# A change to a kernel

A Trainium2 kernel in raw Bass for eight cores. Each change is traced through the code before it is run; then its result is given, and at the end why.

## The inputs

From the reference program:

~~~python
D_MODEL = 4096
BATCH = 4
SEQ = 4096
DEPTH = 1
CHUNK = 64
N_META = 16
Q_BLOCK = 128
NEG_INF = -1e30
RMS_EPS = 1e-6
MIX_WIDTH = D_MODEL
DIFF_WIDTH = MIX_WIDTH // 2
MLA_WIDTH = MIX_WIDTH - DIFF_WIDTH
DIFF_HEAD_DIM = 128
DIFF_V_DIM = 2 * DIFF_HEAD_DIM
DIFF_HEADS = DIFF_WIDTH // DIFF_V_DIM
DIFF_QK_WIDTH = DIFF_HEADS * 2 * DIFF_HEAD_DIM
MLA_NOPE = 128
MLA_ROPE = 64
MLA_V_DIM = 128
MLA_HEADS = MLA_WIDTH // MLA_V_DIM
Q_LORA = 1536
KV_LORA = 512
ROPE_THETA = 10000.0
IN_SIZES = (DIFF_QK_WIDTH, DIFF_QK_WIDTH, DIFF_WIDTH, DIFF_WIDTH,
            Q_LORA, KV_LORA, MLA_ROPE, MLA_WIDTH)
IN_WIDTH = sum(IN_SIZES)
kernel_name = 'hybrid_diffattn_mla_meta_chunk_causal'
def setup_inputs(seed: int = 0) -> dict:
    key = jax.random.key(seed)
    ks = jax.random.split(key, 16)
    f32 = jnp.float32
    nrm = lambda k, shape, s: jax.random.normal(k, shape, f32) * s
    gain = lambda k, shape: 1.0 + 0.02 * jax.random.normal(k, shape, f32)
    return {
        'x': nrm(ks[0], (BATCH, SEQ, D_MODEL), 1.0),
        'meta_tokens': nrm(ks[1], (N_META, D_MODEL), 1.0),
        'norm_pre': gain(ks[2], (DEPTH, D_MODEL)),
        'w_in': nrm(ks[3], (DEPTH, D_MODEL, IN_WIDTH), D_MODEL ** -0.5),
        'diff_lambda_q1': nrm(ks[4], (DEPTH, DIFF_HEAD_DIM), 0.1),
        'diff_lambda_k1': nrm(ks[5], (DEPTH, DIFF_HEAD_DIM), 0.1),
        'diff_lambda_q2': nrm(ks[6], (DEPTH, DIFF_HEAD_DIM), 0.1),
        'diff_lambda_k2': nrm(ks[7], (DEPTH, DIFF_HEAD_DIM), 0.1),
        'diff_subln': gain(ks[8], (DEPTH, DIFF_V_DIM)),
        'mla_norm_q': gain(ks[9], (DEPTH, Q_LORA)),
        'mla_norm_kv': gain(ks[10], (DEPTH, KV_LORA)),
        'w_uq': nrm(ks[11], (DEPTH, Q_LORA, MLA_HEADS * (MLA_NOPE + MLA_ROPE)), Q_LORA ** -0.5),
        'w_ukv': nrm(ks[12], (DEPTH, KV_LORA, MLA_HEADS * (MLA_NOPE + MLA_V_DIM)), KV_LORA ** -0.5),
        'w_out': nrm(ks[13], (DEPTH, MIX_WIDTH, D_MODEL), MIX_WIDTH ** -0.5),
        'norm_post': gain(ks[14], (DEPTH, D_MODEL)),
    }
~~~

## The kernel

This version passes the check below. Parts that the changes do not touch are left out, as marked.

~~~python
from contextlib import ExitStack
import numpy as np
import concourse.bass as bass
import concourse.mybir as mybir
from concourse.bass_utils import run_bass_kernel_spmd
F32 = mybir.dt.float32
BF16 = mybir.dt.bfloat16
AF = mybir.ActivationFunctionType
ALU = mybir.AluOpType
AX = mybir.AxisListType
ENGS = ['pe', 'act', 'dve', 'pool', 'sp']
SEM_CAP = 12000
DEBUG = False
class T:
    __slots__ = ('name', 'w', 'r')
    def __init__(self, name=''):
        self.name = name
        self.w = None
        self.r = []
class Op:
    __slots__ = ('eng', 'fn', 'raw', 'oth', 'dma', 'key', 'sig', 'sem', 'val', 'name')
class Prog:
# ... lines 23 to 27 left out
    def add(self, eng, fn, reads=(), writes=(), dma=0, key=None, name='', ports=()):
        op = Op()
        op.eng, op.fn, op.dma, op.key, op.sig, op.name = eng, fn, dma, key, False, name
        op.sem = None
        op.val = 0
        raw, oth = set(), set()
        for t in reads:
            if t.w is not None:
                raw.add(t.w)
        for t in writes:
            if t.w is not None:
                oth.add(t.w)
            for r in t.r:
                oth.add(r)
        for t in reads:
            if not dma:
                t.r = [r for r in t.r if r.dma or r.eng != eng]
            t.r.append(op)
        for t in writes:
            t.w = op
            t.r = []
        for t in ports:
            if t.w is not None and t.w.eng != eng:
                oth.add(t.w)
            t.w = op
        raw.discard(op)
        oth.discard(op)
        op.raw, op.oth = raw, oth
        self.ops[eng].append(op)
        if dma:
            assert key is not None
            self.all_dma.append(op)
        else:
            self.last[eng] = op
        return op
    def barrier(self):
        deps = set(self.all_dma)
        for e in ENGS:
            if self.last[e] is not None:
# ... lines 67 to 75 left out
    def _needed(self, op):
        out = []
        for d in op.raw:
            if d.fn is None:
# ... lines 80 to 83 left out
        for d in op.oth:
            if d.fn is None:
# ... lines 86 to 90 left out
    def emit(self, stack):
        nc = self.nc
        need = {}
        for e in ENGS:
            for op in self.ops[e]:
                nd = self._needed(op)
                need[id(op)] = nd
# ... lines 98 to 100 left out
        def newsem(tag):
            nsem[0] += 1
            return stack.enter_context(nc.semaphore(f"s{nsem[0]}_{tag}"))
        keystate = {}
        for e in ENGS:
            cur = None
            cnt = 0
            for op in self.ops[e]:
                if op.fn is None:
                    continue
                if op.dma:
                    st = keystate.get(op.key)
                    if st is None or st[1] + 16 * op.dma > SEM_CAP:
# ... lines 114 to 118 left out
                elif op.sig:
                    if cur is None or cnt + 1 > SEM_CAP:
# ... lines 121 to 125 left out
        handles = {'pe': 'tensor', 'act': 'scalar', 'dve': 'vector', 'pool': 'gpsimd', 'sp': 'sync'}
        with nc.Block() as block:
            for e in ENGS:
                ops = self.ops[e]
                def body(eng, ops=ops):
                    waited = {}
                    for op in ops:
                        w = {}
                        for d in need[id(op)]:
# ... lines 135 to 141 left out
                        if op.fn is None:
# ... lines 143 to 150 left out
                        elif op.sig:
                            assert ins is not None, op.name
                            ins.then_inc(op.sem, 1)
                getattr(block, handles[e])(body)
class Arena:
# ... lines 156 to 161 left out
    def alloc(self, free_shape, dtype, name=''):
# ... lines 163 to 173 left out
        elif len(free_shape) == 3:
# ... lines 175 to 179 left out
    def at(self, lo, free_shape, dtype):
# ... lines 181 to 184 left out
        t = T()
        for a, b, o in self.recs:
            if a < lo + nbytes and lo < b:
                t.r += [r for r in list(o.r) + [o.w] if r is not None and r not in t.r]
        self.recs.append((lo, lo + nbytes, t))
        self.place[id(t)] = (lo, (nbytes + 63) // 64 * 64)
        return ap, t
    def flat(self, t, dtype):
        lo, n = self.place[id(t)]
# ... lines 194 to 202 left out
def heir(*olds):
    t = T()
    for o in olds:
        t.r += list(o.r) + ([o.w] if o.w is not None else [])
# ... lines 207 to 217 left out
NTOK = 4112
NOWN = 2048
INW = 12352
C_DQ, C_DK, C_DV, C_DG, C_CQ, C_CKV, C_KR, C_MG = 0, 2048, 4096, 6144, 8192, 9728, 10240, 10304
EPS = 1e-6
# ... lines 223 to 228 left out
def build_nc():
# ... lines 230 to 235 left out
    xT = din("xT", [8, 128, 32, 512])
# ... lines 237 to 243 left out
    gpre_d = din("gpre", [128, 32])
    gcq_d = din("gcq", [128, 12])
    gckv_d = din("gckv", [128, 4])
    gsub_d = din("gsub", [1, 256])
    gpost_d = din("gpost", [1, D])
    lam4_d = din("lam4", [4, 128])
    ident_d = din("ident", [128, 128])
    cosk_d = din("cosk", [128, NTOK])
    sink_d = din("sink", [128, NTOK])
# ... lines 253 to 267 left out
    MIX = dscr("MIX", [16, 128, 4096], BF16)
    CK = dscr("CK", [4, 128, NTOK], BF16)
    CQ = dscr("CQ", [12, 128, NOWN], BF16)
    UT = dscr("UT", [4, 128, 32, 512], BF16)
    RP = dscr("RP", [4, 512], F32)
    WOB = nc.dram_tensor("WOB", [16, 128, 8192], BF16, kind="Internal").ap()
    stack = ExitStack()
    with stack:
        arena_t = stack.enter_context(nc.sbuf_tensor("arena", [128, ARENA_BYTES // 4], F32))
        ps_t = stack.enter_context(nc.psum_tensor("ps", [128, 4096], F32))
        P = Prog(nc)
        bank = [ps_t[:, i * 512:(i + 1) * 512] for i in range(8)]
        Tb = [T(f"bank{i}") for i in range(8)]
        dram_T = {}
        def DT(*key):
            t = dram_T.get(key)
            if t is None:
                t = T(str(key))
                dram_T[key] = t
            return t
        A = Arena(arena_t[:], ARENA_BYTES)
        identf = A.alloc([128], F32)
        identb = A.alloc([128], BF16)
        onesb = A.alloc([128], BF16)
        onesf = A.alloc([128], F32)
        gpre = A.alloc([32], F32)
        gcq = A.alloc([12], F32)
        gckv = A.alloc([4], F32)
        gsubB = A.alloc([256], F32)
        lams = A.alloc([8], F32)
        epsc = A.alloc([1], F32)
# ... lines 299 to 315 stand in the diff
            identb=identb, onesb=onesb, Tc=Tc, neglam=neglam, Tlam=Tlam,
            abias_d=abias_d, b2d_d=b2d_d,
            QD=QD, KD=KD, VD=VD, GD=GD, QN=QN, QR=QR, KN=KN, KR=KR, VM=VM, GM=GM, MIX=MIX, w_out=w_out, WOB=WOB))
        cC['main'](const_base, left, keep)
        P.barrier()
        P.emit(stack)
        print("semaphores used:", P.nsem, "ops:", {e: len(P.ops[e]) for e in ENGS})
    return nc
def stage_a(nc, P, A, bank, Tb, DT, c):
# ... lines 325 to 331 stand in the diff
    umo = A.off
    uTm = A.alloc([32, 16], BF16)
    TuTm = T()
    so = A.off
    slab_raw = [A.alloc([8192], BF16, 'slab') for _ in range(3)]
    Tslab = [T() for _ in range(3)]
    ro = A.off
    Rpre = A.alloc([2064], F32)
    TRp = [T() for _ in range(5)]
    rtok = A.alloc([33], F32)
    Trt = [[T() for _ in range(5)] for _ in range(2)]
    xfp = [(A.alloc([512], F32), T()) for _ in range(6)]
    fp = Rot(xfp[0:3])
    acc = A.alloc([512], F32)
    Tacc = T()
    stb = Rot([(A.alloc([512], BF16), T()) for _ in range(4)])
    print("stage A arena bytes", A.off)
    mmb = Rot([0, 1, 2, 3, 4, 5, 6])
    SSB = 7
    sqb = [None]
    def lam_of():
        lamt, Tlt = fp.next()
        lamw, Tlw = fp.next()
        lams, Tlam = c['lams'], c['Tlam']
# ... lines 356 to 361 stand in the diff
            P.add('dve', lambda e, i=i: e.reduce_sum(out=lams[:, i:i + 1], in_=lw4[:, i, :], axis=AX.X), reads=[Tlw], writes=[Tlam])
            P.add('act', lambda e, i=i: e.activation(out=lams[:, 2 + i:3 + i], in_=lams[:, i:i + 1], func=AF.Exp), reads=[Tlam], writes=[Tlam])
        P.add('dve', lambda e: e.tensor_sub(out=lams[:, 4:5], in0=lams[:, 3:4], in1=lams[:, 2:3]), reads=[Tlam], writes=[Tlam])
        P.add('dve', lambda e: e.tensor_scalar_add(out=lams[:, 5:6], in0=lams[:, 4:5], scalar1=-0.2), reads=[Tlam], writes=[Tlam])
    def store(dst, src, srcT, dstTs):
        P.add('sp', lambda e: e.dma_start(out=dst, in_=src), reads=[srcT], writes=dstTs, dma=1, key=('st', id(srcT)))
    def rsqrt(dst, src, inv, rT, wT):
        P.add('act', lambda e: e.activation(out=dst, in_=src, func=AF.Ln, bias=epsc[:, 0:1], scale=inv), reads=rT + [Tc], writes=[wT])
        P.add('act', lambda e: e.activation(out=dst, in_=dst, func=AF.Exp, scale=-0.5), reads=[wT], writes=[wT])
    def rtok_of(phase, t, nblk, n, row, Trow):
        b = mmb.next()
        for i in range(nblk):
            nt = min(128, n)
            P.add('pe', lambda e, i=i, nt=nt: e.matmul(bank[b][0:nt, i:i + 1], lhsT=row[:, 128 * i:128 * i + nt], rhs=identf[:, 0:1], start=True, stop=True),
                  reads=[Trow, Tc], writes=[Tb[b]])
        c0 = 16 * phase + 4 * t if t < 4 else 32
        nt = min(128, n)
        P.add('dve', lambda e: e.tensor_copy(out=rtok[0:nt, c0:c0 + nblk], in_=bank[b][0:nt, 0:nblk]), reads=[Tb[b]], writes=[Trt[phase][t]])
    def prep(phase, t, bufs, lead, q):
        mt = 2 * t + phase
        xr = Rot(bufs)
        held = []
        sm, Tsm = (Rpre[:, 512 * t:512 * t + 512], TRp[t]) if phase == 0 else (acc, Tacc)
        def load(k):
            xa, Txa = xr.next()
            P.add(q, lambda e: e.dma_start(out=xa, in_=xT[mt][:, k, :]), writes=[Txa], dma=1, key=('x', id(Txa)))
# ... lines 388 to 408 stand in the diff
        P.add('pe', lambda e: e.matmul(bank[SSB], lhsT=onesf, rhs=row, start=True, stop=True), reads=[Trow, Tc], writes=[Tb[SSB]])
        rsqrt(row, bank[SSB], 1.0 / D, [Tb[SSB]], Trow)
        for _ in range(3):
            yield
        rtok_of(phase, t, 4, 512, row, Trow)
        if phase == 1:
            P.add('sp', lambda e: e.dma_start(out=RP[t:t + 1, :], in_=row[0:1, :]), reads=[Trow], writes=[DT('RP', t)], dma=1, key='rp')
        yield
    def idle(n):
        for _ in range(n):
            yield
    def load_meta():
# ... lines 421 to 427 stand in the diff
            yield
        P.add('pe', lambda e: e.matmul(bank[SSB][:, 0:16], lhsT=onesf, rhs=Rpre[:, 2048:2064], start=True, stop=True), reads=[TRp[4], Tc], writes=[Tb[SSB]])
        rsqrt(Rpre[:, 2048:2064], bank[SSB][:, 0:16], 1.0 / D, [Tb[SSB]], TRp[4])
        for _ in range(6):
            yield
        rtok_of(0, 4, 1, 16, Rpre[:, 2048:2064], TRp[4])
        yield
    bg = [None]
    early = [None]
    after = [None]
    def tick():
        if bg[0] is not None:
            if next(bg[0], 'end') == 'end':
                bg[0] = None
    phase_ = [0]
    ticks_at = {15}
    def tile_of(t):
        ph = phase_[0]
        if t == 4:
            return dict(n=16, u=lambda k: uTm[:, k, :], Tu=lambda k: TuTm, R=Rpre[:, 2048:2064], TR=TRp[4], g0=0, rc=32, blks=[(0, 16)], Trt=Trt[0][4])
        return dict(n=512, u=lambda k: uT[:, t, k, :], Tu=lambda k: TuT[t][k], R=Rpre[:, 512 * t:512 * t + 512], TR=TRp[t], g0=16 + 1024 * t + 512 * ph, own0=512 * t,
                    rc=16 * ph + 4 * t, blks=[(128 * i, 128) for i in range(4)], Trt=Trt[ph][t])
    def mm_fm(ti, wv, Tw, col):
        b = mmb.next()
        n = ti['n']
        for k in range(32):
            P.add('pe', lambda e, k=k: e.matmul(bank[b][:, 0:n], lhsT=wv[:, k, col:col + 128], rhs=ti['u'](k), start=(k == 0), stop=(k == 31)),
                  reads=[Tw, ti['Tu'](k)], writes=[Tb[b]])
            if k in ticks_at:
                tick()
        return b
    def evac_scaled(b, ti, dst, dTs):
        n = ti['n']
        sb, Tsb = stb.next()
        P.add('dve', lambda e: e.tensor_tensor(out=sb[:, 0:n], in0=bank[b][:, 0:n], in1=ti['R'], op=ALU.mult), reads=[Tb[b], ti['TR']], writes=[Tsb])
        store(dst, sb[:, 0:n], Tsb, dTs)
    def job_fm(dst_fn):
        def run(t, buf, Tw):
            ti = tile_of(t)
            wv = buf.rearrange("p (k n) -> p k n", k=32)
            for blk in range(2):
                b = mm_fm(ti, wv, Tw, 128 * blk)
                if early[0] is not None and blk == 0:
                    next(early[0], None)
                dst, dTs = dst_fn(blk, ti)
                evac_scaled(b, ti, dst, dTs)
                tick()
        return run
    krt = []
    def kr_tables(ti):
        n, g0 = ti['n'], ti['g0']
        ck, Tck = fp.next()
        sk, Tsk = fp.next()
        P.add('sp', lambda e: e.dma_start(out=ck[:, 0:n], in_=c['cosk_d'][:, g0:g0 + n]), writes=[Tck], dma=1, key=('x', id(Tck)))
        P.add('sp', lambda e: e.dma_start(out=sk[:, 0:n], in_=c['sink_d'][:, g0:g0 + n]), writes=[Tsk], dma=1, key=('x', id(Tsk)))
        krt.append((ck, Tck, sk, Tsk))
    def job_kr(t, buf, Tw):
        ti = tile_of(t)
        n, g0 = ti['n'], ti['g0']
        wv = buf[:, 0:4096].rearrange("p (k n) -> p k n", k=32)
        b = mm_fm(ti, wv, Tw, 0)
        if not krt:
            kr_tables(ti)
        ck, Tck, sk, Tsk = krt.pop(0)
        if t < (4 if phase_[0] == 0 else 3):
            kr_tables(tile_of(t + 1))
        P.add('dve', lambda e: e.tensor_tensor(out=ck[:, 0:n], in0=ck[:, 0:n], in1=ti['R'], op=ALU.mult), reads=[Tck, ti['TR']], writes=[Tck])
        P.add('dve', lambda e: e.tensor_tensor(out=sk[:, 0:n], in0=sk[:, 0:n], in1=ti['R'], op=ALU.mult), reads=[Tsk, ti['TR']], writes=[Tsk])
        rotate(b, n, ck, Tck, sk, Tsk, KR[:, g0:g0 + n], [DT('KR', g0)])
        tick()
    def rotate(b, n, ck, Tck, sk, Tsk, dst, dTs, t1=None, Tt1=None):
        t2, Tt2 = fp.next()
        for q in range(4):
            s0, d0 = 32 * q, 32 * (q ^ 1)
            P.add('dve', lambda e, s0=s0, d0=d0: e.tensor_tensor(out=t2[d0:d0 + 32, 0:n], in0=bank[b][s0:s0 + 32, 0:n], in1=sk[s0:s0 + 32, 0:n], op=ALU.mult), reads=[Tb[b], Tsk], writes=[Tt2])
        if t1 is None:
            t1, Tt1 = ck, Tck
        P.add('dve', lambda e: e.tensor_tensor(out=t1[:, 0:n], in0=bank[b][:, 0:n], in1=ck[:, 0:n], op=ALU.mult), reads=[Tb[b], Tck], writes=[Tt1])
        sb, Tsb = stb.next()
        P.add('dve', lambda e: e.tensor_tensor(out=sb[:, 0:n], in0=t1[:, 0:n], in1=t2[:, 0:n], op=ALU.add), reads=[Tt1, Tt2], writes=[Tsb])
        store(dst, sb[:, 0:n], Tsb, dTs)
    def job_tm(kind, sl):
        def run(t, buf, Tw):
            ti = tile_of(t)
            wv = buf.rearrange("p (k n) -> p k n", k=32)
            for bi, (c0, nt) in enumerate(ti['blks']):
                b = mmb.next()
                for k in range(32):
                    P.add('pe', lambda e, k=k, c0=c0, nt=nt, b=b: e.matmul(bank[b][0:nt, 0:256], lhsT=ti['u'](k)[:, c0:c0 + nt], rhs=wv[:, k, :], start=(k == 0), stop=(k == 31)),
                          reads=[Tw, ti['Tu'](k)], writes=[Tb[b]])
                rc = ti['rc'] + bi
                if kind == 'v':
                    sb, Tsb = stb.next()
                    P.add('act', lambda e, nt=nt, rc=rc, sb=sb, b=b: e.activation(out=sb[0:nt, 0:256], in_=bank[b][0:nt, 0:256], func=AF.Copy, scale=rtok[0:nt, rc:rc + 1]),
                          reads=[Tb[b], ti['Trt']], writes=[Tsb])
                    g0 = ti['g0'] + c0
                    store(VD[g0:g0 + nt, sl * 256:(sl + 1) * 256], sb[0:nt, 0:256], Tsb, [DT('VD', g0, sl)])
                else:
                    sf, Tsf = fp.next()
# ... lines 527 to 533 stand in the diff
                if bi % 2 == 1 or nt < 128:
                    tick()
        return run
    def slabs_of(kv_only):
        out = []
        for sl in range(2):
            out.append(('w', C_CKV + 256 * sl, job_fm(lambda blk, ti, sl=sl: (CK[2 * sl + blk][:, ti['g0']:ti['g0'] + ti['n']], [DT('CK', ti['g0'], 2 * sl + blk)]))))
        for sl in range(8):
            out.append(('w', C_DK + 256 * sl, job_fm(lambda blk, ti, sl=sl: (KD[2 * sl + blk][:, ti['g0']:ti['g0'] + ti['n']], [DT('KD', ti['g0'], sl, blk)]))))
        for sl in range(8):
            out.append(('w', C_DV + 256 * sl, job_tm('v', sl)))
        out.insert(15, ('kr', 0, job_kr))
        if not kv_only:
            for sl in range(6):
                out.append(('w', C_CQ + 256 * sl, job_fm(lambda blk, ti, sl=sl: (CQ[2 * sl + blk][:, ti['own0']:ti['own0'] + 512], [DT('CQ', ti['own0'], 2 * sl + blk)]))))
# ... lines 549 to 558 left out
    def load_upto(n):
        while len(loaded) < min(n, len(every)):
            i = len(loaded)
            kind, c0, _ = every[i]
            buf, Tw = slab_raw[i % 3], Tslab[i % 3]
            if kind == 'kr':
                P.add('pool', lambda e, buf=buf: [e.dma_start(out=buf[:, 0:4096], in_=w_kr)], writes=[Tw], dma=1, key=('w', i % 3))
            else:
                P.add('pool', lambda e, buf=buf, c0=c0: [e.dma_start(out=buf[:, 2048 * j:2048 * j + 2048], in_=w_in[SLAB_OF[c0]][:, 2048 * j:2048 * j + 2048]) for j in range(4)],
                      reads=[after[0]] if after[0] is not None else [], writes=[Tw], dma=4, key=('w', i % 3))
            loaded.append((buf, Tw))
    def run_slab(i, t):
        buf, Tw = loaded[i]
        every[i][2](t, buf, Tw)
    nX = len(X)
# ... lines 574 to 598 stand in the diff
    bg[0] = chain(*[g for t in range(4) for g in (prep(1, t, xfp[3:6], 2, 'sp'), idle(5), stats(1, t))])
    for i in range(3, nX - 2):
        load_upto(i + 3)
        if every[i][0] == 'kr':
            while bg[0] is not None:
                tick()
            fp.items = xfp
        for t in range(5):
            run_slab(i, t)
    load_upto(nX + 1)
    while bg[0] is not None:
        tick()
    for t in [4, 0, 1, 2, 3]:
        for i in (nX - 2, nX - 1):
            run_slab(i, t)
        if t < 4:
            for j in range(4):
                P.add('sp', lambda e, t=t, j=j: e.dma_start(out=uT[:, t, 8 * j:8 * j + 8, :], in_=UT[t][:, 8 * j:8 * j + 8, :]), reads=[DT('UT', t, k) for k in range(8 * j, 8 * j + 8)],
                      writes=TuT[t][8 * j:8 * j + 8], dma=1, key=('ut', t, j))
            P.add('sp', lambda e, t=t: e.dma_start(out=Rpre[:, 512 * t:512 * t + 512], in_=RP[t:t + 1, :].partition_broadcast(128)), reads=[DT('RP', t)], writes=[TRp[t]], dma=1, key=('rpl', t))
    phase_[0] = 1
    fp.items = xfp
    nE = len(every)
    for i in range(nX, nE - 2):
        load_upto(i + 3)
        for t in range(4):
            run_slab(i, t)
    load_upto(nE)
# ... lines 627 to 633 left out
    Traw = [heir(Tkv) for _ in range(2)]
    Tnrm = [heir(Tkv) for _ in range(2)]
# ... lines 636 to 641 left out
    def load_raw(raw_, Traw_, n, src, srcTs):
        P.add('sp', lambda e: e.dma_start(out=raw_[:, :, 0:n], in_=src), reads=srcTs, writes=[Traw_], dma=1, key=('raw', id(Traw_)))
    def norm_tile(raw_, Traw_, nrm_, Tnrm_, KC_, n, gain, inv, next_load):
        sq, Tsq = None, None
        for k in range(KC_ + 1):
            if k > 0:
                P.add('pe', lambda e, k=k, sq=sq: e.matmul(bank[SSB][:, 0:n], lhsT=onesb, rhs=sq[:, 0:n], start=(k == 1), stop=(k == KC_)), reads=[Tsq, Tc], writes=[Tb[SSB]])
# ... lines 649 to 652 left out
        rsqrt(acc[:, 0:n], bank[SSB][:, 0:n], inv, [Tb[SSB]], Tacc)
        yield
        yield
        for k in range(KC_):
            P.add('dve', lambda e, k=k: e.scalar_tensor_tensor(out=nrm_[:, k, 0:n], in0=raw_[:, k, 0:n], scalar=gain[:, k:k + 1], in1=acc[:, 0:n], op0=ALU.mult, op1=ALU.mult),
                  reads=[Traw_, Tacc, Tc], writes=[Tnrm_])
# ... lines 659 to 662 left out
    def kv_load(j):
        if j < len(kvt):
            g0, n = kvt[j]
            load_raw(raw[j % 2], Traw[j % 2], n, CK[:, :, g0:g0 + n].rearrange("c p t -> p c t"), [DT('CK', g0, k) for k in range(4)])
    def kv_prep(j):
        g0, n = kvt[j]
        return norm_tile(raw[j % 2], Traw[j % 2], nrm[j % 2], Tnrm[j % 2], 4, n, gckv, 1.0 / 512, lambda: kv_load(j + 2))
    kv_load(0)
    kv_load(1)
    wkv, Twkv = uT[:, 0].rearrange("p k t -> p (k t)").rearrange("p (k n) -> p k n", k=4), heir()
    uflat = uT.rearrange("p a k t -> p (a k t)")
    wq = uflat[:, 16384:16384 + 36864].rearrange("p (k n) -> p k n", k=12)
    Twq = []
    def load_wq(rT):
        j = len(Twq) // 3
        lo = 16384 + 9216 * j
        t = heir(*[x for a in range(lo // 16384, (lo + 9215) // 16384 + 1) for x in TuT[a]])
        Twq.extend([t] * 3)
        P.add('pool', lambda e: e.dma_start(out=wq[:, 3 * j:3 * j + 3, :], in_=w_uq[:, 9216 * j:9216 * j + 9216].rearrange("p (k n) -> p k n", k=3)), reads=rT, writes=[t], dma=1, key=('wq', j))
    for t in range(4):
        if t == 1:
            bg[0] = kv_prep(0)
        for i in (nE - 2, nE - 1):
            run_slab(i, t)
        if t == 0:
            Twkv = heir(*TuT[0])
            P.add('pool', lambda e: [e.dma_start(out=wkv[:, k, :], in_=w_ukv[:, 4096 * k:4096 * k + 4096]) for k in range(4)], writes=[Twkv], dma=4, key='wkv')
        elif t == 1:
            load_wq([])
    while bg[0] is not None:
# ... lines 693 to 695 left out
    def q_load(t):
        if t < 4:
            load_raw(qraw[t % 2], Tqraw[t % 2], 512, CQ[:, :, 512 * t:512 * t + 512].rearrange("c p t -> p c t"), [DT('CQ', 512 * t, k) for k in range(12)])
# ... lines 699 to 703 left out
    Tqnrm = [heir(*TuT[3]) for _ in range(2)]
    def q_prep(t):
        return norm_tile(qraw[t % 2], Tqraw[t % 2], qnrm[t % 2], Tqnrm[t % 2], 12, 512, gcq, 1.0 / 1536, lambda: q_load(t + 2))
    for j, (g0, n) in enumerate(kvt):
        bg[0] = kv_prep(j + 1) if j + 1 < len(kvt) else q_prep(0)
# ... lines 709 to 713 left out
        def kn(h, cn=cn, Tcn=Tcn, n=n, g0=g0):
# ... lines 715 to 718 left out
            sb, Tsb = stb.next()
            P.add('dve', lambda e: e.tensor_copy(out=sb[:, 0:n], in_=bank[b][:, 0:n]), reads=[Tb[b]], writes=[Tsb])
            store(KN[h][:, g0:g0 + n], sb[:, 0:n], Tsb, [DT('KN', h, g0)])
            tick()
        def vm(c0, g, cn=cn, Tcn=Tcn, n=n, g0=g0):
# ... lines 724 to 728 left out
            sb, Tsb = stb.next()
            P.add('act', lambda e: e.activation(out=sb[0:nt, :], in_=bank[b][0:nt, :], func=AF.Copy), reads=[Tb[b]], writes=[Tsb])
            store(VM[g0 + c0:g0 + c0 + nt, 512 * g:512 * g + 512], sb[0:nt, :], Tsb, [DT('VM', g0 + c0, g)])
# ... lines 732 to 737 left out
        while bg[0] is not None:
            tick()
    for t in range(4):
        if t < 3:
            bg[0] = q_prep(t + 1)
# ... lines 743 to 745 left out
        for h in range(16):
# ... lines 747 to 750 left out
            sb, Tsb = stb.next()
            P.add('act', lambda e, b=b, sb=sb: e.activation(out=sb, in_=bank[b], func=AF.Copy), reads=[Tb[b]], writes=[Tsb])
            store(QN[h][:, 512 * t:512 * t + 512], sb, Tsb, [DT('QN', h, t)])
            tick()
            if h % 2 == 1:
                pair = h // 2
                if pair == 0:
                    P.add('sp', lambda e, t=t: e.dma_start(out=cq_, in_=c['cosq_d'][:, 512 * t:512 * t + 512]), writes=[Tcq_], dma=1, key='cq')
                    P.add('sp', lambda e, t=t: e.dma_start(out=sq_, in_=c['sinq_d'][:, 512 * t:512 * t + 512]), writes=[Tsq_], dma=1, key='sq')
# ... lines 760 to 765 left out
        while bg[0] is not None:
# ... lines 767 to 774 left out
    A.note(umo, 1024, TuTm)
    A.note(so + 16384 * free[0], 16384, *Traw, *Tnrm)
    A.note(ro, A.off - ro, *[t for _, t in sqb[0].items], *[t for _, t in ropeq], *TRp, *Trt[0], *Trt[1], *[t for _, t in xfp], Tacc, *[t for _, t in stb.items[0:4]])
    return dict(early0=(uo, uo + 32768), main=(uo + 32768, so), qraw0=(so + 16384 * free[1], so + 16384 * free[1] + 12288), qraw0b=(so + 16384 * free[1] + 12288, so + 16384 * free[1] + 16384),
                qraw1=(so + 16384 * free[2], so + 16384 * free[2] + 16384), early1=(so + 16384 * free[0], so + 16384 * free[0] + 16384), rest=(ro, A.nbytes))
def stage_b(nc, P, A, bank, Tb, DT, hl, cC, c):
    identb, Tc, neglam, Tlam = c['identb'], c['Tc'], c['neglam'], c['Tlam']
    QD, KD, VD, GD, QN, QR, KN, KR, VM, GM, MIX = (c[k] for k in ['QD', 'KD', 'VD', 'GD', 'QN', 'QR', 'KN', 'KR', 'VM', 'GM', 'MIX'])
# ... lines 783 to 801 left out
    for _ in range(2):
# ... lines 803 to 807 left out
    QRb = Rot([fit([NOWN], BF16) for _ in range(2)])
    KTb, Vb, QTb = Rot(Ks), Rot(Vs), Rot(Qs)
    PT = Rot([fit([512], BF16) for _ in range(8)])
    Of = Rot([fit([256], F32) for _ in range(8)])
    Ob16 = Rot([fit([256], BF16) for _ in range(6)])
    sqj, Tsqj = fit([256], F32)
    rr = Rot([fit([4], F32) for _ in range(6)])
    ss = Rot([fit([4], F32) for _ in range(4)])
    gate = Rot([fit([2, 256], F32) for _ in range(5)])
    mst = Rot([fit([512], BF16) for _ in range(3)])
    epsc, Tep = fit([1], F32)
    kvt = [(0, 16)] + [(16 + 512 * i, 512) for i in range(8)]
    blks = [0] + [16 + 128 * i for i in range(32)]
    def load_tables():
        P.add('pool', lambda e: e.dma_start(out=abias, in_=c['abias_d']), writes=[Tab], dma=1, key='tb1')
        P.add('pool', lambda e: e.dma_start(out=b2d, in_=c['b2d_d']), writes=[Tb2], dma=1, key='tb3')
        P.add('dve', lambda e: e.memset(epsc, EPS), writes=[Tep])
    def load_kr():
        for buf, Tk, k in ((KRT, Tkr, 'tb4'), (KRT2, Tkr2, 'tb6')):
            P.add('pool', lambda e, buf=buf: e.dma_start(out=buf, in_=KR), reads=[DT('KR', g0) for g0, _ in kvt], writes=[Tk], dma=1, key=k)
# ... lines 828 to 833 left out
    def load_kt(src, rT):
        buf, Tk = KTb.next()
        P.add('pool', lambda e: e.dma_start(out=buf, in_=src), reads=rT, writes=[Tk], dma=1, key=('kt', id(Tk)))
        return buf, Tk
    def load_qt(src, rot, rT):
        buf, Tq = rot.next()
        P.add('pool', lambda e: e.dma_start(out=buf, in_=src), reads=rT, writes=[Tq], dma=1, key=('qt', id(Tq)))
        return buf, Tq
    def load_v(src, col0, parts, rT):
        vb, vm, Tv = Vb.next()
        n = 256 // parts
        s3 = src[16:NTOK, col0:col0 + 256].rearrange("(n p) e -> p n e", p=128)
# ... lines 846 to 850 left out
        def fn(e):
            ins = []
            for i in range(parts):
                o = i * (VP // 2)
                ins += [e.dma_start(out=vb[:, 16 * k:16 * k + 16, o:o + n], in_=s3[:, 16 * k:16 * k + 16, i * n:(i + 1) * n]) for k in range(2)]
                ins.append(e.dma_start(out=vm[0:16, o:o + n], in_=src[0:16, col0 + i * n:col0 + (i + 1) * n]))
            return ins
        P.add('pool', fn, reads=rT, writes=[Tv], dma=3 * parts, key=('v', id(Tv)))
        return vb, vm, Tv
    tiles = []
    def make_unit(src, hb, scale, G, mid_fin, end_fin, pre=None):
        mla = hb is None
        E = 128 if mla else 256
        seq = [(None, None)] + [(p, w) for p in range(2 * G + 2) for w in range(2)]
        for idx, (p, own) in enumerate(seq):
            first = idx == 0
            if p is None:
                k0, nk, mt = 0, 16, 0
            else:
                mt = 1 + 8 * (p // 4) + (p % 4) + 4 * own
                k0, nk = 16 + 128 * (mt - 1), 128
            qbs = [1] if p == 2 * G + 1 else [0, 1]
            mask_qb = p - 2 * G if (p is not None and p >= 2 * G) else None
            st = {}
            def qk(st=st, k0=k0, nk=nk, qbs=qbs, mask_qb=mask_qb, own=own):
# ... lines 876 to 879 left out
                for m in range(2):
                    KT, Tk, QT, Tq = src['K'][m] + src['Q'][m]
                    steps = [(KT[:, k0:k0 + nk], QT[:, 256 * G + q0:256 * G + 256], [Tk, Tq], q0, 256)]
                    if mla:
                        QRT, Tqr = src['QR']
                        steps.append(((KRT if m == 0 else KRT2)[:, k0:k0 + nk], QRT[:, 256 * G + q0:256 * G + 256], [Tkr if m == 0 else Tkr2, Tqr], q0, 256))
                    if mask_qb is not None:
                        if not own:
                            tabs = [17]
                        elif mla:
# ... lines 890 to 892 left out
                        for tb_ in tabs:
                            steps.append((identb, b2d[:, tb_ * 128:(tb_ + 1) * 128], [Tb2, Tc], 128 * mask_qb, 128 * mask_qb + 128))
# ... lines 895 to 897 left out
            def ex(st=st, nk=nk, qbs=qbs, mt=mt):
# ... lines 899 to 905 left out
                elif hb == 0:
# ... lines 907 to 909 left out
                for qs, col in segs:
# ... lines 911 to 914 left out
                    if col is None:
                        P.add('act', lambda e, o_=o_, i_=i_: e.activation(out=o_, in_=i_, func=AF.Exp, scale=scale), reads=[Tb[sbk]], writes=[Tpt])
                    else:
                        ci_ = (G * 33 + mt) * 9 + col
                        P.add('act', lambda e, o_=o_, i_=i_, ci_=ci_: e.activation(out=o_, in_=i_, func=AF.Exp, bias=abias[0:nk, ci_:ci_ + 1], scale=scale),
                              reads=[Tb[sbk], Tab], writes=[Tpt])
            def pv(qb, st=st, nk=nk, mt=mt, first=first, p=p, own=own):
                pt, Tpt = st['pt'], st['Tpt']
                vb, vm, Tv = src['V']
                if True:
                    last = p == 2 * G + qb and own == 1
                    for m in range(2):
                        o = m * (VP // 2) if mla else 0
                        rhs = vm[0:16, o:o + E + 1] if mt == 0 else vb[:, mt - 1, o:o + E + 1]
# ... lines 929 to 933 left out
            elif p == 2 * G + 1 and own == 1:
                post[1] = end_fin
            tiles.append(dict(qk=qk, ex=ex, pv=pv, qbs=qbs, post=post, pre=(pre if first else None)))
    def load_gate(src, G, col0, kind):
        g, Tg = gate.next()
        sv = src[256 * G:256 * G + 256, col0:col0 + 256].rearrange("(b p) e -> p b e", p=128)
        P.add('sp', lambda e: e.dma_start(out=g, in_=sv), reads=[DT(kind, 256 * G + 128 * i, col0 // 256) for i in range(2)], writes=[Tg], dma=1, key=('g', id(Tg)))
        return g, Tg
    def transposes(us, row0, G):
        pb = bank[TB].bitcast(BF16)
        for qb in range(2):
            ob, Tob = us['ob'][qb]
            for eh in range(2):
                P.add('pe', lambda e, ob=ob, eh=eh, qb=qb: e.transpose(out=pb[:, qb * 256 + eh * 128:qb * 256 + eh * 128 + 128], in_=ob[:, eh * 128:eh * 128 + 128], identity=identb),
                      reads=[Tob, Tc], writes=[Tb[TB]])
        ms, Tms = mst.next()
        P.add('dve', lambda e: e.tensor_copy(out=ms, in_=pb[:, 0:512]), reads=[Tb[TB]], writes=[Tms])
        dst = MIX[2 * G:2 * G + 2].rearrange("b p n -> p b n")[:, :, 128 * row0:128 * row0 + 256]
        P.add('sp', lambda e: e.dma_start(out=dst, in_=ms.rearrange("p (b n) -> p b n", b=2)), reads=[Tms], writes=[DT('MIX', row0, G)], dma=1, key=('ms', id(Tms)))
# ... lines 953 to 956 left out
    def unit_pre(u):
        def pre():
# ... lines 959 to 961 left out
            if u == 122:
                i = KTb.i % 4
                room = [Ks[i], Ks[(i + 1) % 4], Vs[Vb.i % 2]]
                cC['early'](room, (wost, Twost))
# ... lines 966 to 968 left out
    for h in range(8):
        src = {}
        def pre_d(h=h, src=src):
            src['K'] = [load_kt(KD[2 * h + m], [DT('KD', g0, h, m) for g0, _ in kvt]) for m in range(2)]
            src['Q'] = [load_qt(QD[2 * h + m], QTb, [DT('QD', 512 * t, h, m) for t in range(4)]) for m in range(2)]
            src['V'] = load_v(VD, h * 256, 1, [DT('VD', g0, h) for g0 in blks])
# ... lines 975 to 981 left out
        for G in range(8):
            us = {'o': {}, 'ob': {}}
            def fin(qb, us=us, h=h, G=G):
# ... lines 985 to 993 left out
                P.add('dve', lambda e: e.tensor_scalar(out=o, in0=bank[b1][:, 0:256], scalar1=r[:, 1:2], scalar2=neglam, op0=ALU.mult, op1=ALU.mult), reads=[Tb[b1], Tr, Tlam], writes=[To])
                P.add('dve', lambda e: e.scalar_tensor_tensor(out=o, in0=bank[b0][:, 0:256], scalar=r[:, 0:1], in1=o, op0=ALU.mult, op1=ALU.add), reads=[Tb[b0], Tr, To], writes=[To])
                P.add('dve', lambda e: e.tensor_tensor(out=sqj, in0=o, in1=o, op=ALU.mult), reads=[To], writes=[Tsqj])
                P.add('dve', lambda e: e.reduce_sum(out=sst[:, qb:qb + 1], in_=sqj, axis=AX.X), reads=[Tsqj], writes=[Tss])
            def rs(us=us):
                sst, Tss = us['ss']
                P.add('act', lambda e: e.activation(out=sst[:, 0:2], in_=sst[:, 0:2], func=AF.Ln, bias=epsc[:, 0:1], scale=1.0 / 256), reads=[Tss, Tep], writes=[Tss])
                P.add('act', lambda e: e.activation(out=sst[:, 2:4], in_=sst[:, 0:2], func=AF.Exp, scale=-0.5), reads=[Tss], writes=[Tss])
            def gated(us=us):
                sst, Tss = us['ss']
                g, Tg = us['g']
                for qb in range(2):
# ... lines 1006 to 1008 left out
                    P.add('dve', lambda e, qb=qb, o=o, ob=ob: e.scalar_tensor_tensor(out=ob, in0=o, scalar=sst[:, 2 + qb:3 + qb], in1=g[:, qb, :], op0=ALU.mult, op1=ALU.mult),
                          reads=[To, Tss, Tg], writes=[Tob])
# ... lines 1011 to 1016 left out
            gates.append(lambda us=us, h=h, G=G: us.update(g=load_gate(GD, G, h * 256, 'dg')))
            make_unit(src, h, sc_d, G, mid, end, pre=unit_pre(h * 8 + G))
    for hp in range(8):
        src = {}
        def pre_m(hp=hp, src=src):
            src['K'] = [load_kt(KN[2 * hp + m], [DT('KN', 2 * hp + m, g0) for g0, _ in kvt]) for m in range(2)]
            src['Q'] = [load_qt(QN[2 * hp + m], QTb, [DT('QN', 2 * hp + m, t) for t in range(4)]) for m in range(2)]
            src['QR'] = load_qt(QR[hp], QRb, [DT('QR', hp, t) for t in range(4)])
            src['V'] = load_v(VM, hp * 256, 2, [DT('VM', g0, hp // 2) for g0 in blks])
# ... lines 1026 to 1028 left out
        for G in range(8):
            us = {'ob': {}}
            def fin(qb, us=us, hp=hp, G=G):
                g, Tg = us['g']
# ... lines 1033 to 1038 left out
                for m in range(2):
                    bk = OB[2 * qb + m]
                    P.add('dve', lambda e, m=m, bk=bk: e.scalar_tensor_tensor(out=ob[:, 128 * m:128 * m + 128], in0=bank[bk][:, 0:128], scalar=r[:, m:m + 1], in1=g[:, qb, 128 * m:128 * m + 128], op0=ALU.mult, op1=ALU.mult),
                          reads=[Tb[bk], Tr, Tg], writes=[Tob])
# ... lines 1043 to 1048 left out
            gates.append(lambda us=us, hp=hp, G=G: us.update(g=load_gate(GM, G, hp * 256, 'mg')))
            make_unit(src, None, sc_m, G, mid, end, pre=unit_pre(64 + hp * 8 + G))
# ... lines 1051 to 1058 left out
    def start(t):
        if t['pre'] is not None:
            t['pre']()
        t['qk']()
    def run_pv(i, qb):
        t = tiles[i]
        t['pv'](qb)
        if t['post'][qb] is not None:
# ... lines 1067 to 1089 left out
    return [f for _, f in deferred], [A.place[id(t)] for _, t in (Ob16.items[(Ob16.i - 1) % 6], Ob16.items[(Ob16.i - 2) % 6], mst.items[mst.i % 3])]
def stage_c(nc, P, A, bank, Tb, DT, c):
# ... lines 1092 to 1094 left out
    def load_mix(slot, tb, part):
        m, Tm = mixs[slot]
        a, b = (0, NR) if part == 0 else (NR, 32)
        P.add('sp', lambda e: e.dma_start(out=m[:, a:b, :], in_=MIX[tb][:, 128 * a:128 * b].rearrange("p (k t) -> p k t", k=b - a)), reads=[DT('MIX', r, tb // 2) for r in range(a, b, 2)], writes=[Tm[part]], dma=1, key=('mix', slot, part))
# ... lines 1099 to 1101 left out
    def early(room, wost):
# ... lines 1103 to 1105 left out
        taken.append(A.place[id(wost[1])])
        for buf in room:
            flat = buf[0] if len(buf) == 2 else A.flat(buf[-1], BF16)
            taken.append(A.place[id(buf[-1])])
# ... lines 1110 to 1117 left out
    def main(base, extra, keep):
# ... lines 1119 to 1128 left out
        Y = [[fit([512], F32) for _ in range(8)] for _ in range(4)]
        gp = [fit([512], F32) for _ in range(8)]
        xr = Rot([fit([512], F32) for _ in range(8)])
        junk, Tjunk = fit([256], BF16)
        ssy = [fit([16], F32) for _ in range(4)]
        rsy = [fit([2], F32) for _ in range(4)]
        print("stage C room left", sum(b - a for a, b in holes))
        mmb = Rot([0, 1, 2, 3, 4, 5, 6])
        P.add('act', lambda e: [e.dma_start(out=gp[i][0], in_=gpost_d[:, 512 * i:512 * i + 512].partition_broadcast(128)) for i in range(8)], writes=[g[1] for g in gp], dma=8, key='gp')
# ... lines 1138 to 1150 left out
        def load_x(tb, i):
            x, Tx = xr.next()
            P.add('act', lambda e: e.dma_start(out=x, in_=xo[128 * tb:128 * tb + 128, 512 * i:512 * i + 512]), writes=[Tx], dma=1, key=('xr', id(Tx)))
            return x, Tx
        def scale_of(slot):
# ... lines 1156 to 1158 left out
            P.add('dve', lambda e: e.tensor_scalar(out=r[:, 0:1], in0=r[:, 0:1], scalar1=1.0 / D, scalar2=EPS, op0=ALU.mult, op1=ALU.add), reads=[Tr], writes=[Tr])
            P.add('act', lambda e: e.activation(out=r[:, 0:1], in_=r[:, 0:1], func=AF.Sqrt), reads=[Tr], writes=[Tr])
            P.add('dve', lambda e: e.reciprocal(out=r[:, 1:2], in_=r[:, 0:1]), reads=[Tr], writes=[Tr])
        def final(slot, i, xt):
# ... lines 1163 to 1165 left out
            P.add('dve', lambda e: e.scalar_tensor_tensor(out=y, in0=y, scalar=r[:, 1:2], in1=gp[i][0], op0=ALU.mult, op1=ALU.mult), reads=[Ty, Tr, gp[i][1]], writes=[Ty])
# ... lines 1167 to 1215 left out
    return dict(early=early, late=late, main=main)
def _tables(par):
# ... lines 1218 to 1249 left out
    sd, sm = np.float32(128.0 ** -0.5), np.float32(192.0 ** -0.5)
# ... lines 1251 to 1262 left out
def make_in_maps(x, meta_tokens, norm_pre, w_in, diff_lambda_q1, diff_lambda_k1, diff_lambda_q2, diff_lambda_k2,
# ... lines 1264 to 1270 left out
    shared = dict(
# ... lines 1272 to 1275 left out
        gpre=_colmajor(norm_pre[0], 32), gcq=_colmajor(mla_norm_q[0], 12), gckv=_colmajor(mla_norm_kv[0], 4),
        gsub=f(diff_subln)[0:1], gpost=f(norm_post)[0:1],
# ... lines 1278 to 1307 left out
~~~

## The check

Each version is built for the chip and then run in the instruction-level simulator with its race detector on. The run must end, and the outputs must be finite and agree with the reference within bounds. A version can fail by a data race, a semaphore race, a deadlock, NaN or inf, wrong values, a read of memory that it has not written, or a refusal by the build. The simulator fills memory that was never written with NaN and refuses most reads of bytes that still belong to an earlier tile.

## Change 1, to the kernel above

~~~diff
--- before.py
+++ after.py
@@ -299,17 +299,17 @@
         Tc = T("consts")
         Tlam = T("lam")
         const_base = A.off
-        P.add('sp', lambda e: [e.dma_start(out=dst, in_=src) for dst, src in ((gpre, gpre_d), (identf, ident_d), (gcq, gcq_d), (gckv, gckv_d), (gsubB, gsub_d.partition_broadcast(128)))],
-              writes=[Tc], dma=5, key='c')
+        Tg, Tgs = T("gain"), T("gsub")
+        P.add('sp', lambda e: e.dma_start(out=gpre, in_=gpre_d), writes=[Tg], dma=1, key='g0')
+        P.add('act', lambda e: [e.dma_start(out=dst, in_=src) for dst, src in ((identf, ident_d), (gcq, gcq_d), (gckv, gckv_d))], writes=[Tc], dma=3, key='c')
         P.add('dve', lambda e: e.tensor_copy(out=identb, in_=identf), reads=[Tc], writes=[Tc])
         P.add('dve', lambda e: e.memset(onesb, 1.0), writes=[Tc])
         P.add('dve', lambda e: e.memset(onesf, 1.0), writes=[Tc])
         P.add('dve', lambda e: e.memset(epsc, EPS), writes=[Tc])
-        P.add('dve', lambda e: e.tensor_scalar_mul(out=gsubB, in0=gsubB, scalar1=0.8), reads=[Tc], writes=[Tc])
         neglam = lams[:, 5:6]
         holes = stage_a(nc, P, A, bank, Tb, DT, dict(
             xT=xT, xTm=xTm, w_in=w_in, w_kr=w_kr, w_uq=w_uq, w_ukv=w_ukv, KD=KD, VD=VD, GD=GD, QD=QD, QN=QN, QR=QR, KN=KN, KR=KR, VM=VM, GM=GM,
-            CK=CK, CQ=CQ, UT=UT, RP=RP, epsc=epsc, onesb=onesb, onesf=onesf, identf=identf, gpre=gpre, gcq=gcq, gckv=gckv, gsubB=gsubB, Tc=Tc,
+            CK=CK, CQ=CQ, UT=UT, RP=RP, epsc=epsc, onesb=onesb, onesf=onesf, identf=identf, gpre=gpre, gcq=gcq, gckv=gckv, gsubB=gsubB, Tc=Tc, Tg=Tg, Tgs=Tgs, gsub_d=gsub_d,
             lams=lams, Tlam=Tlam, lam4_d=lam4_d, cosk_d=cosk_d, sink_d=sink_d, cosq_d=cosq_d, sinq_d=sinq_d))
         cC = stage_c(nc, P, A, bank, Tb, DT, dict(MIX=MIX, xo=xo, gpost_d=gpost_d, out_d=out_d, WOB=WOB))
         left, keep = stage_b(nc, P, A, bank, Tb, DT, holes, cC, dict(ps=ps_t[:],
@@ -325,7 +325,7 @@
     xT, xTm, w_in, w_kr, w_uq, w_ukv = c['xT'], c['xTm'], c['w_in'], c['w_kr'], c['w_uq'], c['w_ukv']
     KD, VD, GD, QD, QN, QR, KN, KR, VM, GM = (c[k] for k in ['KD', 'VD', 'GD', 'QD', 'QN', 'QR', 'KN', 'KR', 'VM', 'GM'])
     CK, CQ, UT, RP = c['CK'], c['CQ'], c['UT'], c['RP']
-    epsc, onesb, onesf, identf, gpre, gcq, gckv, gsubB, Tc = (c[k] for k in ['epsc', 'onesb', 'onesf', 'identf', 'gpre', 'gcq', 'gckv', 'gsubB', 'Tc'])
+    epsc, onesb, onesf, identf, gpre, gcq, gckv, gsubB, Tc, Tg, Tgs = (c[k] for k in ['epsc', 'onesb', 'onesf', 'identf', 'gpre', 'gcq', 'gckv', 'gsubB', 'Tc', 'Tg', 'Tgs'])
     uo = A.off
     uT = A.alloc([4, 32, 512], BF16, 'uT')
     TuT = [[T() for _ in range(32)] for _ in range(4)]
@@ -356,6 +356,8 @@
         lt4 = lamt.rearrange("p (a b) -> p a b", a=4)
         lw4 = lamw.rearrange("p (a b) -> p a b", a=4)
         P.add('sp', lambda e: [e.dma_start(out=lt4[:, i, :], in_=c['lam4_d'][i:i + 1, :].partition_broadcast(128)) for i in range(4)], writes=[Tlt], dma=4, key='lam')
+        P.add('sp', lambda e: e.dma_start(out=gsubB, in_=c['gsub_d'].partition_broadcast(128)), writes=[Tgs], dma=1, key='gs')
+        P.add('dve', lambda e: e.tensor_scalar_mul(out=gsubB, in0=gsubB, scalar1=0.8), reads=[Tgs], writes=[Tgs])
         P.add('dve', lambda e: e.memset(lams, 0.0), writes=[Tlam])
         for i in range(2):
             P.add('dve', lambda e, i=i: e.tensor_mul(out=lw4[:, i, :], in0=lt4[:, 2 * i, :], in1=lt4[:, 2 * i + 1, :]), reads=[Tlt], writes=[Tlw])
@@ -388,21 +390,32 @@
             held.append((xa, Txa))
         for k in range(lead):
             load(k)
+        owed = [None]
+        def add():
+            if owed[0] is not None:
+                xa, Txa = owed[0]
+                P.add('dve', lambda e, xa=xa: e.tensor_tensor(out=sm, in0=sm, in1=xa, op=ALU.add), reads=[Txa, Tsm], writes=[Tsm])
+                owed[0] = None
         for k in range(32):
             if k + lead < 32:
                 load(k + lead)
             xa, Txa = held.pop(0)
-            if phase == 0:
-                P.add('act', lambda e, xa=xa, k=k: e.activation(out=uT[:, t, k, :], in_=xa, func=AF.Copy, scale=gpre[:, k:k + 1]), reads=[Txa, Tc], writes=[TuT[t][k]])
+            if mt == 0 and k % 2 == 1:
+                P.add('dve', lambda e, xa=xa, k=k: e.tensor_scalar_mul(out=uT[:, t, k, :], in0=xa, scalar1=gpre[:, k:k + 1]), reads=[Txa, Tg], writes=[TuT[t][k]])
+            elif phase == 0:
+                P.add('act', lambda e, xa=xa, k=k: e.activation(out=uT[:, t, k, :], in_=xa, func=AF.Copy, scale=gpre[:, k:k + 1]), reads=[Txa, Tg], writes=[TuT[t][k]])
             else:
                 sb, Tsb = stb.next()
-                P.add('dve', lambda e, xa=xa, sb=sb, k=k: e.tensor_scalar_mul(out=sb, in0=xa, scalar1=gpre[:, k:k + 1]), reads=[Txa, Tc], writes=[Tsb])
+                P.add('dve', lambda e, xa=xa, sb=sb, k=k: e.tensor_scalar_mul(out=sb, in0=xa, scalar1=gpre[:, k:k + 1]), reads=[Txa, Tg], writes=[Tsb])
                 store(UT[t][:, k, :], sb, Tsb, [DT('UT', t, k)])
             if k == 0:
                 P.add('act', lambda e, xa=xa: e.activation(out=sm, in_=xa, func=AF.Square), reads=[Txa], writes=[Tsm])
             else:
                 P.add('act', lambda e, xa=xa: e.activation(out=xa, in_=xa, func=AF.Square), reads=[Txa], writes=[Txa])
-                P.add('dve', lambda e, xa=xa: e.tensor_tensor(out=sm, in0=sm, in1=xa, op=ALU.add), reads=[Txa, Tsm], writes=[Tsm])
+                add()
+                owed[0] = (xa, Txa)
+                if mt > 0 or k == 31:
+                    add()
             yield
     def stats(phase, t):
         row, Trow = (Rpre[:, 512 * t:512 * t + 512], TRp[t]) if phase == 0 else (acc, Tacc)
@@ -421,7 +434,7 @@
         P.add('sp', lambda e: e.dma_start(out=acc, in_=xTm), writes=[Tacc], dma=1, key='xm')
     def prep_meta():
         x3 = acc.rearrange("p (k t) -> p k t", k=32)
-        P.add('dve', lambda e: e.tensor_tensor(out=uTm, in0=x3, in1=gpre.unsqueeze(2).to_broadcast([128, 32, 16]), op=ALU.mult), reads=[Tacc, Tc], writes=[TuTm])
+        P.add('dve', lambda e: e.tensor_tensor(out=uTm, in0=x3, in1=gpre.unsqueeze(2).to_broadcast([128, 32, 16]), op=ALU.mult), reads=[Tacc, Tg], writes=[TuTm])
         P.add('act', lambda e: e.activation(out=acc, in_=acc, func=AF.Square), reads=[Tacc], writes=[Tacc])
         P.add('dve', lambda e: e.reduce_sum(out=Rpre[:, 2048:2064], in_=acc.rearrange("p (k t) -> p t k", k=32), axis=AX.X), reads=[Tacc], writes=[TRp[4]])
         for _ in range(6):
@@ -527,7 +540,7 @@
                     P.add('act', lambda e, rc=rc, sf=sf, b=b: e.activation(out=sf[:, 0:256], in_=bank[b][:, 0:256], func=AF.Silu, scale=rtok[:, rc:rc + 1]),
                           reads=[Tb[b], ti['Trt']], writes=[Tsf])
                     if kind == 'dg':
-                        P.add('dve', lambda e, sf=sf: e.tensor_tensor(out=sf[:, 0:256], in0=sf[:, 0:256], in1=gsubB, op=ALU.mult), reads=[Tsf, Tc], writes=[Tsf])
+                        P.add('dve', lambda e, sf=sf: e.tensor_tensor(out=sf[:, 0:256], in0=sf[:, 0:256], in1=gsubB, op=ALU.mult), reads=[Tsf, Tgs], writes=[Tsf])
                     o0 = ti['own0'] + c0
                     dst = GD if kind == 'dg' else GM
                     store(dst[o0:o0 + 128, sl * 256:(sl + 1) * 256], sf[:, 0:256], Tsf, [DT(kind, o0, sl)])
@@ -574,25 +587,34 @@
     def chain(*gens):
         for g in gens:
             yield from g
-    load_upto(1)
-    load_meta()
-    for _ in prep(0, 0, xfp, 4, 'act'):
-        pass
-    after[0] = TuT[0][16]
-    load_upto(3)
-    after[0] = None
-    ticks_at.clear()
-    ticks_at.update((4, 9, 14, 19, 24, 29))
-    for t in range(5):
-        if t < 4:
-            early[0] = stats(0, t)
-            bg[0] = prep(0, t + 1, xfp, 4, 'act') if t < 3 else prep_meta()
-        for i in range(3):
-            run_slab(i, t)
+    def drain():
         for gen in (early, bg):
             while gen[0] is not None:
                 if next(gen[0], 'end') == 'end':
                     gen[0] = None
+    load_upto(1)
+    for _ in prep(0, 0, xfp, 4, 'sp'):
+        pass
+    load_meta()
+    for i, k in ((2, 22), (3, 31)):
+        after[0] = TuT[0][k]
+        load_upto(i)
+    after[0] = None
+    ticks_at.clear()
+    ticks_at.update((4, 9, 14, 19, 24, 29))
+    for t in range(3):
+        early[0] = stats(0, t)
+        bg[0] = prep(0, t + 1, xfp, 4, 'act') if t != 1 else chain(prep(0, 2, xfp, 4, 'act'), prep_meta())
+        for i in range(3):
+            run_slab(i, t)
+        drain()
+    early[0] = stats(0, 3)
+    for i in range(3):
+        for t in (3, 4):
+            run_slab(i, t)
+        if i < 2:
+            load_upto(4 + i)
+    drain()
     ticks_at.clear()
     ticks_at.add(15)
     lam_of()
~~~

### Trace

1. The diff, hunk by hunk.
   - Constants: `gpre` loads on `sp` under `Tg`, key `'g0'`. `identf`, `gcq` and `gckv` load on `act` under `Tc`, key `'c'`, `dma=3`. The `gsubB` load and its multiply by 0.8 leave.
   - `stage_a` unpacks `Tg` and `Tgs`.
   - `lam_of` gains the `gsubB` load (key `'gs'`) and its scaling.
   - `prep`: the add into `sm` may be delayed by one trip; odd k of `mt == 0` scale on `dve`; gain reads move to `Tg`.
   - `prep_meta` reads `Tg`; `'dg'` reads `Tgs`.
   - Driver: `prep(0, 0, ...)` loads on `'sp'` instead of `'act'`; `load_meta()` follows it; slabs 1 and 2 are gated on `TuT[0][22]` and `TuT[0][31]`; tiles 3 and 4 run together; `prep_meta` is chained after `prep(0, 2)`.

2. Do the constants have their writers before their readers? The `act` DMA writes `Tc`. `e.tensor_copy(out=identb, in_=identf)` reads `Tc`, so `dve` waits for the DMA, and three memsets follow on `dve`. `Tc.w` ends as the `epsc` memset, which `dve` issues only after that wait. A reader of `gcq` waiting on that memset is therefore behind the load. `gpre` readers now name `Tg`, whose writer is its own DMA. Closed.

3. Is `gsubB` filled before use? `lam_of()` is called after the first three slabs, and its load precedes its multiply through `Tgs`. The `'dg'` reader uses `own0`, which the tile 4 dictionary lacks, so it belongs to own-token jobs. The list that places it is left out, but `Tgs` orders whatever is emitted after `lam_of`. Nothing printed puts a `'dg'` job among the first three slabs: two `C_CKV` and one `C_DK`.

4. Can the delayed add lose its buffer? There are six buffers and `lead` is 4. At trip k, `load(k + lead)` takes slot (k+4) mod 6, the slot of k-2.
   - k=0: `sm` is the square. k=1: nothing is owed, then slot 1 is owed. k=2: slot 1 is added, slot 2 is owed.
   - k=16: the load of 20 goes to slot 2, last used by 14. The add of 14 was emitted at trip 15. The load's write of `Txa` lists that add in `t.r`.
   - k=31: the add of 30, then 31 is owed and added at once.
   All 31 adds occur. For odd k the `dve` scaling reads `xa` before the `act` Square overwrites it, and the Square's write of `Txa` collects that reader. Closed.

5. Is the schedule sound? t=0 preps tile 1; t=1 preps tile 2 and the meta tile; t=2 preps tile 3. Each trip ends in `drain()`, so `uTm` and its row exist before `run_slab(i, 4)`. `stats(0, 3)` gives its matmul and rsqrt at its first `next`, before tile 3's first evacuation. `load_upto(4)` comes after slab 0 has served tiles 3 and 4, and index 3 reuses buffer 0, whose readers are all emitted. `load_upto(5)` is likewise after slab 1. `acc` is filled by `load_meta` before `prep_meta`, and phase 0 of `prep` does not touch it. Closed.

6. What do the semaphore values become once the queue of `prep(0, 0)` changes? The load is `P.add(q, ..., key=('x', id(Txa)))`: the key holds the buffer, not the queue. In `emit`, values are handed out by `for e in ENGS:` and inside it `for op in self.ops[e]`, with `ENGS = ['pe', 'act', 'dve', 'pool', 'sp']`. State is taken with `keystate.get(op.key)`, one state per key across engines, tested as `st[1] + 16 * op.dma > SEM_CAP`. So every `act` DMA of a key is numbered before any `sp` DMA of that key.

7. Was that order right before the change? Phase 0 loads of all four tiles were on `act`; the `sp` loads of phase 1 and the rope tables came later. Numbering order and execution order agreed for every slot.

8. The numbers after the change, for slot 0. `prep(0, 1)`, `prep(0, 2)` and `prep(0, 3)` stay on `act`. Each makes a fresh `Rot(bufs)`, so slot 0 receives k = 0, 6, 12, 18, 24, 30: six loads per tile, 18 in all, with values 16 to 288. The cap of 12000 is far off, so no new semaphore starts. The `sp` list is numbered next: `prep(0, 0)`, k=0 gets 304, k=6 gets 320. Yet these execute first. Slots 2 to 5 get five loads per tile, 15 in all, so their first `sp` value is 256.

9. Does the first consumer reach its value? The first `act` Copy of `uT[:, 0, 0, :]` reads `Txa`, whose `w` is the `sp` load with value 304. When that load lands the semaphore holds 16; the Trainium skill's DMA page says a completion brings 16 in all. `act` waits for 304. The remaining 288 would come from the 18 `act` loads, which stand behind this very Copy in the `act` program. `sp` loads 1 to 5 use other slots; load 6 needs slot 0's readers, which include the waiting `act` ops, so `sp` stops as well. `dve` meets the same at k=1: value 304 against 16.

10. Could an unseen line undo this? Lines 114 to 118 assign within this per-engine loop, and lines 135 to 141 form the waits. The printed iteration order and the engine-free key fix the numbering; nothing printed sorts by emission or splits the state by queue. The keys `'g0'`, `'gs'` and `'c'` stay on one queue each. Pool, waiting on `TuT[0][22]`, and the tensor engine, needing `uT`, stall behind `act`.

11. Forecast: dependencies and tile lifetimes hold, but the shared key numbers the `sp` loads of tile 0 after the `act` loads of tiles 1 to 3. The first consumer then waits for 304 where only 16 can arrive, on every schedule. That comes before any output or any competing increment, so the run should stop in a deadlock.

Verdict before the run: it deadlocks (chance of passing: 4 in 100).

### Result

The version deadlocked.

~~~text
DeadlockException: Deadlock detected!
simulate(): machine quiescent with 5 timeline(s) still parked — deadlock:
  Core 0: ACT waits for SP, SP waits for ACT.
  Core 0: ACT is stuck at I-60007 (EventSemaphore, just before kernel.py:406): s4_d (Sem103) is 16 and must be >= 304. SP I-81726 (DMACopy, kernel.py:389) would add 16, but comes 2 instructions after I-81724, where SP is stuck; 23 more instructions would add to it. What other engines have yet to add would bring it only to 112, and what ACT would add comes after this wait.
  Core 0: SP is stuck at I-81724 (EventSemaphore, just before kernel.py:389): s3_act (Sem102) is 0 and must be >= 2. ACT I-60008 (Activation, kernel.py:406) would add 1, but comes 1 instruction after I-60007, where ACT is stuck; 4182 more instructions would add to it.
  Core 0: PE is stuck at I-46 (EventSemaphore, just before kernel.py:467): s3_act (Sem102) is 0 and must be >= 1. ACT I-60008 (Activation, kernel.py:406) would add 1, but comes 1 instruction after I-60007, where ACT is stuck; 4182 more instructions would add to it.
  Core 0: DVE is stuck at I-72472 (EventSemaphore, just before kernel.py:404): s5_d (Sem104) is 16 and must be >= 304. ACT I-60123 (DMACopy, kernel.py:389) would add 16, but comes 116 instructions after I-60007, where ACT is stuck; 26 more instructions would add to it.
  Core 0: PL is stuck at I-80517 (EventSemaphore, just before kernel.py:580): s3_act (Sem102) is 0 and must be >= 34. ACT I-60008 (Activation, kernel.py:406) would add 1, but comes 1 instruction after I-60007, where ACT is stuck; 4182 more instructions would add to it.
~~~

## Trying a fix

Steps 6, 8 and 9 found it: ACT waits for `s4_d` >= 304 at 16, and DVE for `s5_d` >= 304 at 16. No key may span two queues, so the key in `load` must separate `act` loads; the `sp` move then stays.

~~~diff
--- before.py
+++ after.py
@@ -387,5 +387,5 @@
         def load(k):
             xa, Txa = xr.next()
-            P.add(q, lambda e: e.dma_start(out=xa, in_=xT[mt][:, k, :]), writes=[Txa], dma=1, key=('x', id(Txa)))
+            P.add(q, lambda e: e.dma_start(out=xa, in_=xT[mt][:, k, :]), writes=[Txa], dma=1, key=('x', id(Txa)) if q == 'sp' else ('x', q, id(Txa)))
             held.append((xa, Txa))
         for k in range(lead):
~~~

Each `x` key now belongs to one queue, so numbers rise in the order in which that queue issues: slot 0 starts at 16 on `sp`, and tiles 1 to 3 count on their own semaphore. Buffer reuse across queues is still ordered through `Txa`. Six more semaphores are needed, and the total is not printed. The stall also hid everything after tile 0, including the new slab order, though the trace closes those parts. Chance of passing: 86 in 100.

The patched version passed the check.

The run confirms that separate counts for the `act` and `sp` loads cure the fault and that the new slab order behind it passes; the patched version was not run on a chip. The cause's "No key may span two queues" is too strong: the first kernel shared these keys and passed, because numbering matched execution. The patch gives up six semaphores and no part of the change; `kr_tables` may keep sharing the `sp` key.

## Why change 1 failed

The rule comes from `emit`: a key shared by two queues is sound only where the engine order of `ENGS` is also the order in which the loads run. Before the change it was, since every phase 0 load was on `'act'` and `sp` used the keys later. The waits are fixed in the program, and a completed DMA adds 16, so a chip would hang too; not run.

The trace in hindsight. The forecast was right, and by the real cause; steps 6 to 9 decided it, and they hold. Slots 0 and 1 carry 3 × 6 × 16 = 288 before their first `sp` value; slots 2 to 5 carry 3 × 5 × 16 = 240. Pool's `>= 34` fits `TuT[0][22]`: 12 `act` scalings plus 22 squares.

Step 3 leaned on the left-out list of slabs and step 10 on unseen lines 114 to 118 and 135 to 141. The deadlock settled step 10's doubt. Step 3's stayed open until the patched version passed, since that run went through the `'dg'` jobs.

To carry over. When a change moves some DMAs to another queue, check whether their completion key is shared with DMAs on another queue, and if so whether the code numbers the increments in the order in which they will execute.
